# A change to a kernel

A Trainium2 kernel in Tile. Each change is traced through the code before it is run; then its result is given, and at the end why.

## The inputs

From the reference program:

~~~python
D_MODEL = 1024
BATCH = 1
SEQ = 512
DEPTH = 1
N_HEADS = 8
HEAD_DIM = D_MODEL // (2 * N_HEADS)
ATTN_WIDTH = N_HEADS * 2 * HEAD_DIM
ROT_DIM = HEAD_DIM // 4
ROPE_THETA = 500000.0
Q_BLOCK = 128
POOL_WINDOWS = (2, 4, 8, 16)
N_POOL_GROUPS = len(POOL_WINDOWS)
POOL_WIDTH = D_MODEL
POOL_GROUP_DIM = POOL_WIDTH // N_POOL_GROUPS
IN_COLS = POOL_WIDTH + 3 * ATTN_WIDTH + 2 * D_MODEL
N_EXPERTS = 16
EC_CAPACITY_FACTOR = 2
D_FF = ((8 * D_MODEL // 3 + 255) // 256) * 256
RMS_EPS = 1e-6
POS_OFFSET_MAX = 1024
kernel_name = "hybrid_pool_diffattn_ec_moe_encoder"
_drawn_inputs = setup_inputs
def setup_inputs(seed: int = 0) -> dict:
    key = jax.random.key(seed)
    ks = jax.random.split(key, 24)
    f32 = jnp.float32
    nrm = lambda k, shape, fan_in: jax.random.normal(k, shape, f32) * (fan_in ** -0.5)
    x = jax.random.normal(ks[0], (BATCH, SEQ, D_MODEL), f32)
    offsets = jax.random.randint(ks[1], (BATCH, 1), 0, POS_OFFSET_MAX, dtype=jnp.int32)
    positions = offsets + jnp.arange(SEQ, dtype=jnp.int32)[None, :]
    return {
        "x": x,
        "positions": positions,
        "g_mix": 1.0 + 0.02 * jax.random.normal(ks[2], (DEPTH, D_MODEL), f32),
        "w_in": nrm(ks[3], (DEPTH, D_MODEL, IN_COLS), D_MODEL),
        "w_pool_mix": nrm(ks[4], (DEPTH, N_POOL_GROUPS, POOL_GROUP_DIM, POOL_GROUP_DIM), POOL_GROUP_DIM),
        "pool_scale": 1.0 + 0.02 * jax.random.normal(ks[5], (DEPTH, POOL_WIDTH), f32),
        "w_pool_out": nrm(ks[6], (DEPTH, POOL_WIDTH, D_MODEL), POOL_WIDTH),
        "lam_q1": 0.1 * jax.random.normal(ks[7], (DEPTH, HEAD_DIM), f32),
        "lam_k1": 0.1 * jax.random.normal(ks[8], (DEPTH, HEAD_DIM), f32),
        "lam_q2": 0.1 * jax.random.normal(ks[9], (DEPTH, HEAD_DIM), f32),
        "lam_k2": 0.1 * jax.random.normal(ks[10], (DEPTH, HEAD_DIM), f32),
        "g_subln": 1.0 + 0.02 * jax.random.normal(ks[11], (DEPTH, 2 * HEAD_DIM), f32),
        "w_attn_out": nrm(ks[12], (DEPTH, ATTN_WIDTH, D_MODEL), ATTN_WIDTH),
        "w_out": nrm(ks[13], (DEPTH, D_MODEL, D_MODEL), D_MODEL),
        "g_ffn": 1.0 + 0.02 * jax.random.normal(ks[14], (DEPTH, D_MODEL), f32),
        "w_router": nrm(ks[15], (DEPTH, D_MODEL, N_EXPERTS), D_MODEL),
        "w_gate": nrm(ks[16], (DEPTH, N_EXPERTS, D_MODEL, D_FF), D_MODEL),
        "w_up": nrm(ks[17], (DEPTH, N_EXPERTS, D_MODEL, D_FF), D_MODEL),
        "w_down": nrm(ks[18], (DEPTH, N_EXPERTS, D_FF, D_MODEL), D_FF),
        "g_final": 1.0 + 0.02 * jax.random.normal(ks[19], (D_MODEL,), f32),
    }
def setup_inputs(seed=0):
    import zlib
    import numpy as np
    out = dict(_drawn_inputs(seed))
    spreads = {}
    factors = {'g_mix': 2.764,
     'pool_scale': 4.224,
     'lam_k1': 3.179,
     'lam_q2': 6.756,
     'lam_k2': 8.0,
     'g_subln': 4.671,
     'g_ffn': 4.361,
     'g_final': 2.831}
    for name, (base, spread) in spreads.items():
        noise = np.random.default_rng([zlib.crc32(name.encode()), seed]).standard_normal(out[name].shape)
        drawn = base * np.exp(spread * noise) if base else spread * noise
        out[name] = __import__('jax').numpy.asarray(drawn.astype(out[name].dtype))
    for name, factor in factors.items():
        out[name] = (out[name] * factor).astype(out[name].dtype)
    return out
~~~

## The kernel

This version passes the check below. Lines that stand in the diff are not repeated here, as marked.

~~~python
import math
from contextlib import ExitStack
import numpy as np
import concourse.bass as bass
import concourse.tile as tile
from concourse import mybir
from concourse.masks import make_identity
F32 = mybir.dt.float32
F32R = mybir.dt.float32r
I32 = mybir.dt.int32
AF = mybir.ActivationFunctionType
ALU = mybir.AluOpType
AX = mybir.AxisListType
PSUM = bass.MemoryType.PSUM
P = 128
S = 512
D = 1024
KT = D // P
NTT = S // P
NH = 8
HD = 64
F = 2816
FH = F // 2
NF = F // P
NE = 16
CAP = 64
EPS = 1e-6
ROT = 16
LAM_INIT = 0.8 - 0.6 * math.exp(-0.3 * 0)
WINDOWS = (2, 4, 8, 16)
CHUNKS = ((0, 512), (512, 512), (1024, 384))
TWO_PI = 2.0 * math.pi
C1 = 6.28125
# ... lines 34 to 55 stand in the diff
    def split(dst_h, dst_l, src, eng=None, scale=1.0):
        A.activation(dst_h, src, AF.Copy, scale=scale)
        if isinstance(scale, float):
            (eng or V).tensor_tensor(dst_l, src, dst_h.bitcast(F32), op=ALU.subtract)
        else:
            V.scalar_tensor_tensor(dst_l, src, scale, dst_h.bitcast(F32), op0=ALU.mult, op1=ALU.subtract)
    def mm3(ps, lh, ll, rh, rl, first, last):
        T.matmul(ps, lh, rh, start=first, stop=False)
        T.matmul(ps, lh, rl, start=False, stop=False)
# ... lines 65 to 79 stand in the diff
    rbc = p1.tile([P, S], F32, name="rbc")
    rn = p1.tile([P, NTT], F32, name="rn")
# ... lines 82 to 347 stand in the diff
    s2 = ctx.enter_context(pool("s2", side="right"))
    mw = ctx.enter_context(pool("mw", side="right"))
    psM = ctx.enter_context(tc.tile_pool(name="psM", bufs=1, space=PSUM, reuse_waits="tile"))
    def gu():
# ... lines 352 to 368 stand in the diff
        for k in range(KT):
            T.matmul(pl_[:, :NE], xt[:, k], wr[:, k], start=(k == 0), stop=(k == KT - 1))
        V.tensor_reduce(sm[:, 2:3], pl_[:, :NE], axis=AX.X, op=ALU.max)
        V.scalar_tensor_tensor(sm[:, 3:4], sm[:, 2:3], -1.0, rf[:, t:t + 1], op0=ALU.mult, op1=ALU.mult)
        ex = mw.tile([P, NE], F32, name="ex", bufs=2)
# ... lines 374 to 413 stand in the diff
        nslot[0] += 1
        if i < NS1:
            return s1.tile([P, F], F32, name="sl1", bufs=NS1)
        return s2.tile([P, F], F32, name="sl2", bufs=NS2)
# ... lines 418 to 426 stand in the diff
            for k in range(KT):
                w = slot()
                SP.dma_start(w, a[wname][e, k])
                for i, (c0, n) in enumerate(CHUNKS):
# ... lines 431 to 449 stand in the diff
            SP.dma_start(w[:, :2 * D].rearrange("p (f c) -> p f c", f=2), a["w_down"][e, f0 // 2])
# ... lines 451 to 476 stand in the diff
    d = p % HD
    half = ROT // 2
    inv = 500000.0 ** (-np.arange(half) * 2.0 / ROT)
    cv = np.zeros((P, 16), np.float32)
    cv[:, 0] = np.where(d < ROT, inv[d % half], 0)
    cv[:, 1] = np.where(d < half, -2.0, np.where(d < ROT, 2.0, 0.0))
    cv[:, 2] = 1.0
    cv[:, 3:7] = -0.5
    cv[:, 7] = math.pi / 2
    t = np.arange(S)
    border = np.ones((4, 2, PAD), np.float32)
    for g, w in enumerate(WINDOWS):
        cnt = np.clip(t + w // 2, 0, S) - np.clip(t - w // 2, 0, S)
# ... lines 490 to 499 stand in the diff
    def stat(w):
        n = w.shape[1] // P
        return w.reshape(KT, P, n, P).transpose(2, 1, 0, 3).reshape(n, P, D)
    def pk(v):
        return v.reshape(KT, P).T
    return {
        "x": x.reshape(NTT, P, D),
        "xT": x.T.reshape(KT, P, S),
        "positions": i["positions"].reshape(1, S),
        "g_mix": pk(i["g_mix"]),
        "w_c": stat(np.concatenate([w_in[:, :3 * D], w_in[:, 4 * D:]], axis=1)),
        "w_v": w_in[:, 3 * D:4 * D].reshape(2, 4, P, 4, 256).transpose(3, 0, 2, 1, 4).reshape(4, 2, P, D),
        "w_pool_mix": i["w_pool_mix"].reshape(4, 2, P, 256).transpose(0, 2, 1, 3).reshape(4, P, 512),
        "pool_scale": pk(i["pool_scale"]),
        "w_pool_out": stat(i["w_pool_out"].reshape(D, D)),
        "lam_q1": i["lam_q1"].reshape(1, HD),
        "lam_k1": i["lam_k1"].reshape(1, HD),
        "lam_q2": i["lam_q2"].reshape(1, HD),
        "lam_k2": i["lam_k2"].reshape(1, HD),
        "g_subln": i["g_subln"].reshape(P, 1),
        "w_attn_out": stat(i["w_attn_out"].reshape(D, D)),
        "w_out": i["w_out"].reshape(KT, P, D),
        "g_ffn": pk(i["g_ffn"]),
        "w_router": i["w_router"].reshape(KT, P, NE).transpose(1, 0, 2),
        "w_gate": i["w_gate"].reshape(NE, KT, P, F),
        "w_up": i["w_up"].reshape(NE, KT, P, F),
        "w_down": i["w_down"].reshape(NE, NF // 2, 2, P, D).transpose(0, 1, 3, 2, 4),
        "g_final": i["g_final"].reshape(1, D),
    }
def kernel(**inputs):
    import concourse.bacc as _bacc
    from concourse.bass_utils import run_bass_kernel_spmd as _run
    ins = _layout({k: np.asarray(v) for k, v in inputs.items()})
    ins.update(_shape_constants())
    nc = _bacc.Bacc("TRN2", target_bir_lowering=False, num_devices=1)
    arrays, aps = {}, {}
    for name, v in ins.items():
        v = np.ascontiguousarray(v)
        arrays[f"in_{name}_dram"] = v
        aps[name] = nc.dram_tensor(f"in_{name}_dram", v.shape, mybir.dt.from_np(v.dtype), kind="ExternalInput").ap()
    out = nc.dram_tensor("out_0_dram", (NTT, P, D), F32, kind="ExternalOutput").ap()
    with tile.TileContext(nc) as tc:
        block_kernel(tc, aps, out)
    r = _run(nc, [arrays], core_ids=[0])
    return r.results[0]["out_0_dram"].reshape(1, S, D)
~~~

## The check

Each version is built for the chip and then run in the instruction-level simulator with its race detector on. The run must end, and the outputs must be finite and agree with the reference within bounds. A version can fail by a data race, a semaphore race, a deadlock, NaN or inf, wrong values, a read of memory that it has not written, or a refusal by the build. The simulator fills memory that was never written with NaN and refuses most reads of bytes that still belong to an earlier tile. Tile gives a tile its slot at its first write; tiles of one tag take their slots in the order in which the code first writes them, while other ready work may be reordered; a deadlock over slots is found when the kernel is built. The race detector takes semaphore waits and drains, with what follows from them, as order. Queue order serves between TensorE's matmuls and transposes, except in the row-tile case below; on another engine it does not order a compute instruction's write after an earlier compute instruction's read, whatever the distance. It also counts as data races, when nothing orders them, two engines on one PSUM bank and 32-partition quadrant, reads included; two matmuls from different row tiles of one tiling mode into one bank and quadrant; and two Pool instructions in which different Q7 cores both read or both write the same 16 partitions, the cores being counted from each operand's start partition. A wait on an engine's compute instruction covers its earlier compute instructions. Most reads of SBUF or PSUM bytes last written under another tensor's name are refused, padding included.

## Change 1, to the kernel above

~~~diff
--- before.py
+++ after.py
@@ -34,22 +34,21 @@
 C2 = TWO_PI - C1
 MAGIC = 1.5 * 2.0 ** 23
 PAD = 8
+NS1, NS2 = 8, 4
 def block_kernel(tc, a, out):
     nc = tc.nc
     V, A, G, T, SP = nc.vector, nc.scalar, nc.gpsimd, nc.tensor, nc.sync
     ctx = ExitStack()
     def pool(name, bufs=1, **kw):
         return tc.tile_pool(name=name, bufs=bufs, reuse_waits="tile", **kw)
+    def cols(i, n=P):
+        return slice(i * n, (i + 1) * n)
     cst = ctx.enter_context(pool("cst"))
     ident = cst.tile([P, P], F32, name="ident")
-    make_identity(nc, ident)
     cv = cst.tile([P, 16], F32, name="cv")
-    SP.dma_start(cv, a["consts"])
+    gv = cst.tile([P, 2, KT], F32, name="gv")
     invf, sgn2, ones1 = cv[:, 0:1], cv[:, 1:2], cv[:, 2:3]
     neghalf, halfpi = cv[:, 3:7], cv[:, 7:8]
-    gv = cst.tile([P, 3, KT], F32, name="gv")
-    SP.dma_start(gv[:, 0], a["g_mix"])
-    gsl = cst.tile([P, 1], F32, name="gsl")
     def rsqrt(dst, src, tmp, n):
         V.tensor_scalar(tmp, src, 1.0 / n, EPS, op0=ALU.mult, op1=ALU.add)
         G.tensor_tensor(dst, tmp, neghalf[:, 0:dst.shape[-1]], op=ALU.pow)
@@ -65,15 +64,10 @@
         T.matmul(ps, ll, rh, start=False, stop=last)
     wp_cm = pool("wp", side="right")
     wp = wp_cm.__enter__()
-    toggle = [0]
-    def load_w(src, n=D, pool_l=False):
-        raw = wp.tile([P, D], F32, name="wraw", bufs=3)
-        SP.dma_start(raw[:, :n], src)
-        hl = wp.tile([P, 2, D], F32R, name="whl", bufs=3)
-        split(hl[:, 0, :n], hl[:, 1, :n], raw[:, :n], eng=G if pool_l else V)
-        return hl
     p1_cm = pool("p1")
     p1 = p1_cm.__enter__()
+    psA_cm = tc.tile_pool(name="psA", bufs=2, space=PSUM, reuse_waits="tile")
+    psA = psA_cm.__enter__()
     hT = p1.tile([P, 2, KT, S], F32R, name="hT")
     Ct = p1.tile([P, S], F32, name="Ct")
     St = p1.tile([P, S], F32, name="St")
@@ -82,266 +76,396 @@
     nlam = p1.tile([P, 1], F32, name="nlam")
     psc = p1.tile([P, KT], F32, name="psc")
     gs = p1.tile([P, 1], F32, name="gs")
-    psA_cm = tc.tile_pool(name="psA", bufs=2, space=PSUM, reuse_waits="tile")
-    psA = psA_cm.__enter__()
+    msum = p1.tile([P, KT, S], F32, name="msum")
     def bank(tag):
         return psA.tile([P, S], F32, name=tag, tag=tag)
-    w0 = load_w(a["w_c"][0])
+    queue = []
+    loaded = []
+    def load_next():
+        src, n, eng = queue[len(loaded)]
+        raw = wp.tile([P, D], F32, name="wraw", bufs=3)
+        SP.dma_start(raw[:, :n], src)
+        hl = wp.tile([P, 2, D], F32R, name="whl", bufs=3)
+        split(hl[:, 0, :n], hl[:, 1, :n], raw[:, :n], eng=eng)
+        loaded.append(hl)
+    taken = [0]
+    def weights(ahead=2):
+        i = taken[0]
+        taken[0] += 1
+        while len(loaded) <= min(i + ahead, len(queue) - 1):
+            load_next()
+        return loaded[i]
+    def add_w(src, n=D, eng=None):
+        queue.append((src, n, eng))
+    def acc_k(ps, w, xh, xl):
+        for k in range(KT):
+            mm3(ps, w[:, 0, cols(k)], w[:, 1, cols(k)], xh(k), xl(k), k == 0, k == KT - 1)
+            if k % 2 == 1:
+                yield
+    def hmul(ps, w):
+        return acc_k(ps, w, lambda k: hT[:, 0, k], lambda k: hT[:, 1, k])
+    def run(gen):
+        for _ in gen:
+            pass
+    GROUPS = (3, 2, 1, 0)
+    for g in GROUPS:
+        for j in range(2):
+            add_w(a["w_c"][2 * g + j])
+            if g != 3 and j == 1:
+                add_w(a["w_pool_mix"][g + 1], 512)
+    add_w(a["w_c"][8])
+    add_w(a["w_pool_mix"][0], 512)
+    add_w(a["w_c"][16])
+    add_w(a["w_v"][0, 0])
+    add_w(a["w_v"][0, 1])
+    def plan(h):
+        t = []
+        if h + 1 < NH:
+            t += [("q", h + 1), ("k", h + 1)]
+            if h % 2 == 1:
+                t.append(("v", (h + 1) // 2))
+        t += [("pool", 2 * h), ("pool", 2 * h + 1)] if h < 4 else [("ga", h - 4)]
+        return t
+    for h in range(NH):
+        for kind, i in plan(h):
+            if kind == "q":
+                add_w(a["w_c"][8 + i], eng=G)
+            elif kind == "k":
+                add_w(a["w_c"][16 + i], eng=G)
+            elif kind == "v":
+                add_w(a["w_v"][i, 0])
+                add_w(a["w_v"][i, 1])
+            elif kind == "pool":
+                add_w(a["w_c"][24 + i], eng=G)
+                add_w(a["w_pool_out"][i])
+            else:
+                add_w(a["w_c"][32 + i])
+    add_w(a["w_c"][36])
+    add_w(a["w_c"][37])
+    for d in range(KT):
+        add_w(a["w_attn_out"][d])
+        if d < 2:
+            add_w(a["w_c"][38 + d])
+    for k in range(KT):
+        add_w(a["w_out"][k])
+    mo = {}
+    def mo_tile(key):
+        mo[key] = p1.tile([P, 2, S], F32R, name="mo", bufs=10)
+        return mo[key]
     with pool("st", side="right") as st:
+        load_next()
+        SP.dma_start(gv[:, 0], a["g_mix"])
+        SP.dma_start(cv, a["consts"])
+        w0 = weights(0)
+        sc0 = psA.tile([P, 2, S], F32, name="sc")
         for k in range(KT):
-            xk = st.tile([P, S], F32, name="xk", bufs=4)
+            xk = st.tile([P, S], F32, name="xk", bufs=5)
             SP.dma_start(xk, a["xT"][k])
             split(hT[:, 0, k], hT[:, 1, k], xk, scale=gv[:, 0, k:k + 1])
-        SP.dma_start(psc, a["pool_scale"])
-        SP.dma_start(gsl, a["g_subln"])
-        V.tensor_scalar(psc, psc, 0.5, None, op0=ALU.mult)
-        V.tensor_scalar(gs, gsl, (1.0 - LAM_INIT) * 0.5, None, op0=ALU.mult)
+        load_next()
+        run(hmul(sc0[:, 0], w0))
         ss = st.tile([P, NTT], F32, name="ss")
         sst = st.tile([P, NTT], F32, name="sst")
-        for t in range(NTT):
-            xn = st.tile([P, D], F32, name="xn", bufs=2)
+        xns = []
+        for t in range(NTT):
+            xn = st.tile([P, D], F32, name="xn", bufs=4)
             SP.dma_start(xn, a["x"][t])
+            xns.append(xn)
+        w1 = weights(1)
+        make_identity(nc, ident)
+        for t in range(NTT):
             junk = st.tile([P, D], F32, name="junk", bufs=1)
-            A.activation(junk, xn, AF.Square, accum_out=ss[:, t:t + 1])
+            A.activation(junk, xns[t], AF.Square, accum_out=ss[:, t:t + 1])
         rsqrt(rn, ss, sst, D)
+        run(hmul(sc0[:, 1], w1))
         pr = bank("at")
         for t in range(NTT):
-            T.transpose(pr[:, t * P:(t + 1) * P], rn[:, t:t + 1].to_broadcast([P, P]), ident)
+            T.transpose(pr[:, cols(t)], rn[:, t:t + 1].to_broadcast([P, P]), ident)
         A.copy(rbc, pr)
-        lv = st.tile([P, 4, HD], F32, name="lv")
-        for i, n in enumerate(("lam_q1", "lam_k1", "lam_q2", "lam_k2")):
-            SP.dma_start(lv[:, i], a[n].to_broadcast([P, HD]))
-        lj = st.tile([P, 2, HD], F32, name="lj")
-        ls = st.tile([P, 2], F32, name="ls")
-        V.tensor_tensor(lj[:, 0], lv[:, 0], lv[:, 1], op=ALU.mult)
-        V.tensor_tensor(lj[:, 1], lv[:, 2], lv[:, 3], op=ALU.mult)
-        V.tensor_reduce(ls, lj, axis=AX.X, op=ALU.add)
-        le = st.tile([P, 2], F32, name="le")
-        A.activation(le, ls, AF.Exp)
-        V.scalar_tensor_tensor(nlam, le[:, 1:2], -LAM_INIT, le[:, 0:1], op0=ALU.add, op1=ALU.subtract)
-        pi = st.tile([P, S], I32, name="pi")
-        SP.dma_start(pi, a["positions"].to_broadcast([P, S]))
-        pf = st.tile([P, S], F32, name="pf")
-        V.tensor_copy(pf, pi)
-        ang = st.tile([P, S], F32, name="ang")
-        V.tensor_scalar(ang, pf, invf, None, op0=ALU.mult)
-        nt = st.tile([P, S], F32, name="nt")
-        V.tensor_scalar(nt, ang, 1.0 / TWO_PI, MAGIC, op0=ALU.mult, op1=ALU.add)
-        V.tensor_scalar(nt, nt, -MAGIC, None, op0=ALU.add)
-        V.scalar_tensor_tensor(ang, nt, -C1, ang, op0=ALU.mult, op1=ALU.add)
-        V.scalar_tensor_tensor(ang, nt, -C2, ang, op0=ALU.mult, op1=ALU.add)
-        sh = st.tile([P, S], F32, name="sh")
-        ch = st.tile([P, S], F32, name="ch")
-        A.activation(sh, ang, AF.Sin, scale=0.5)
-        V.scalar_tensor_tensor(ang, ang, -1.0, ang, op0=ALU.mult, op1=ALU.max)
-        A.activation(ch, ang, AF.Sin, scale=-0.5, bias=halfpi)
-        V.scalar_tensor_tensor(St, sh, sgn2, ch, op0=ALU.mult, op1=ALU.mult)
-        V.tensor_tensor(St, St, rbc, op=ALU.mult)
-        V.tensor_tensor(sh, sh, sh, op=ALU.mult)
-        V.tensor_scalar(sh, sh, -2.0, 1.0, op0=ALU.mult, op1=ALU.add)
-        V.tensor_tensor(Ct, sh, rbc, op=ALU.mult)
-    def ctile(w):
-        ps = bank("ip")
-        for k in range(KT):
-            c = slice(k * P, (k + 1) * P)
-            mm3(ps, w[:, 0, c], w[:, 1, c], hT[:, 0, k], hT[:, 1, k], k == 0, k == KT - 1)
-        return ps
-    mix = []
-    with pool("pl", side="right") as pl:
+        pl_cm = pool("pl", side="right")
+        pl = pl_cm.__enter__()
         bd = pl.tile([P, 4, 2, PAD], F32, name="bd")
         SP.dma_start(bd, a["border"])
-        for g, w in enumerate(WINDOWS):
-            pooled = pl.tile([P, 2, 2, S], F32R, name="pooled", bufs=2)
-            wm = load_w(a["w_pool_mix"][g], n=512)
+        SP.dma_start(psc, a["pool_scale"])
+        V.tensor_scalar(psc, psc, 0.5, None, op0=ALU.mult)
+        pooled = {}
+        def windows(g, sc):
+            w = WINDOWS[g]
+            pooled[g] = pl.tile([P, 2, 2, S], F32R, name="pooled", bufs=2)
+            n = S + 2 * PAD
             for j in range(2):
-                ct = 2 * g + j
-                ps = ctile(w0 if ct == 0 else load_w(a["w_c"][ct]))
-                u = pl.tile([P, S + 2 * PAD], F32, name="u", bufs=2)
+                u = pl.tile([P, n], F32, name="u", bufs=2)
                 V.memset(u[:, 0:PAD], 0.0)
                 V.memset(u[:, S + PAD:], 0.0)
-                V.tensor_tensor(u[:, PAD:S + PAD], ps, rbc, op=ALU.mult)
-                n = S + 2 * PAD
-                cur, lo, hi = u, 0, n
-                sh_ = 1
-                first = True
-                while sh_ < w:
-                    nx = pl.tile([P, n], F32, name="sw", bufs=3)
-                    if first:
+                V.tensor_tensor(u[:, PAD:S + PAD], sc[:, j], rbc, op=ALU.mult)
+                cur, lo, hi, d = u, 0, n, 0
+                while (1 << d) < w:
+                    nx = pl.tile([P, n], F32, name="sw", bufs=2)
+                    if d == 0:
                         V.tensor_tensor(nx[:, 1:n], cur[:, 0:n - 1], cur[:, 1:n], op=ALU.add)
-                        lo, hi = 1, n
-                        first = False
+                        lo = 1
                     else:
-                        d = sh_ // 2
-                        V.tensor_tensor(nx[:, lo + d:hi - d], cur[:, lo:hi - 2 * d], cur[:, lo + 2 * d:hi],
+                        q = 1 << (d - 1)
+                        V.tensor_tensor(nx[:, lo + q:hi - q], cur[:, lo:hi - 2 * q], cur[:, lo + 2 * q:hi],
                                         op=ALU.add)
-                        lo, hi = lo + d, hi - d
+                        lo, hi = lo + q, hi - q
                     cur = nx
-                    sh_ *= 2
+                    d += 1
                 for b, o in ((0, PAD), (1, S)):
                     V.tensor_tensor(cur[:, o:o + PAD], cur[:, o:o + PAD], bd[:, g, b], op=ALU.mult)
                 pq = pl.tile([P, S], F32, name="pq", bufs=2)
                 V.scalar_tensor_tensor(pq, cur[:, PAD:S + PAD], 1.0 / w, u[:, PAD:S + PAD],
                                        op0=ALU.mult, op1=ALU.subtract)
-                split(pooled[:, 0, j], pooled[:, 1, j], pq)
+                split(pooled[g][:, 0, j], pooled[g][:, 1, j], pq)
+        def mix(g):
+            wm = weights()
             for c in range(2):
                 ps = bank("ip")
                 for k in range(2):
                     o = slice(k * 256 + c * P, k * 256 + c * P + P)
-                    mm3(ps, wm[:, 0, o], wm[:, 1, o], pooled[:, 0, k], pooled[:, 1, k], k == 0, k == 1)
-                mt = p1.tile([P, 2, S], F32R, name="mo", bufs=10)
+                    mm3(ps, wm[:, 0, o], wm[:, 1, o], pooled[g][:, 0, k], pooled[g][:, 1, k], k == 0, k == 1)
+                mt = mo_tile(("mix", 2 * g + c))
                 split(mt[:, 0], mt[:, 1], ps, scale=psc[:, 2 * g + c:2 * g + c + 1])
-                mix.append(mt)
-    def kproj(w, xs):
-        ps = bank("ip")
-        for k in range(KT):
-            c = slice(k * P, (k + 1) * P)
-            mm3(ps, w[:, 0, c], w[:, 1, c], xs[k][:, 0], xs[k][:, 1], k == 0, k == KT - 1)
-        return ps
-    def gate(ct, pool_):
-        ps = ctile(load_w(a["w_c"][ct]))
-        z = pool_.tile([P, S], F32, name="gz", bufs=1)
-        V.tensor_tensor(z, ps, rbc, op=ALU.mult)
-        A.activation(z, z, AF.Tanh, scale=0.5)
-        return z
-    msum = p1.tile([P, KT, S], F32, name="msum")
-    def pool_out(d):
-        z = gate(24 + d, p1)
-        ps = kproj(load_w(a["w_pool_out"][d]), mix)
-        V.scalar_tensor_tensor(msum[:, d], z, 1.0, ps, op0=ALU.add, op1=ALU.mult)
-    MASK = list(range(8, 16)) + list(range(8)) + list(range(16, 32))
-    oT = []
-    with pool("at", side="right") as at:
-        def rope_proj(ct, tag):
-            ps = ctile(load_w(a["w_c"][ct], pool_l=True))
-            shf = at.tile([P, S], F32, name="shf", bufs=1)
-            V.stream_shuffle(shf, ps, MASK)
-            t1 = at.tile([P, S], F32, name="t1", bufs=1)
-            V.tensor_tensor(t1, ps, Ct, op=ALU.mult)
-            G.tensor_tensor(shf, shf, St, op=ALU.mult)
-            V.tensor_tensor(t1, t1, shf, op=ALU.add)
-            hl = at.tile([P, 2, S], F32R, name=tag, bufs=2)
-            split(hl[:, 0], hl[:, 1], t1)
-            return hl
-        def v_proj(pair):
-            ws = [load_w(a["w_v"][pair, i]) for i in range(2)]
-            vt = at.tile([P, 2, NTT, 256], F32R, name="vt", bufs=2)
+        def tables():
+            SP.dma_start(gs, a["g_subln"])
+            V.tensor_scalar(gs, gs, (1.0 - LAM_INIT) * 0.5, None, op0=ALU.mult)
+            lv = st.tile([P, 4, HD], F32, name="lv")
+            for i, n in enumerate(("lam_q1", "lam_k1", "lam_q2", "lam_k2")):
+                SP.dma_start(lv[:, i], a[n].to_broadcast([P, HD]))
+            lj = st.tile([P, 2, HD], F32, name="lj")
+            ls = st.tile([P, 2], F32, name="ls")
+            V.tensor_tensor(lj[:, 0], lv[:, 0], lv[:, 1], op=ALU.mult)
+            V.tensor_tensor(lj[:, 1], lv[:, 2], lv[:, 3], op=ALU.mult)
+            V.tensor_reduce(ls, lj, axis=AX.X, op=ALU.add)
+            le = st.tile([P, 2], F32, name="le")
+            pi, ang, nt, sh, ch = (st.tile([P, S], F32, name="xk", bufs=5) for _ in range(5))
+            pi = pi.bitcast(I32)
+            SP.dma_start(pi, a["positions"].to_broadcast([P, S]))
+            V.tensor_copy(ang, pi)
+            V.tensor_scalar(ang, ang, invf, None, op0=ALU.mult)
+            V.tensor_scalar(nt, ang, 1.0 / TWO_PI, MAGIC, op0=ALU.mult, op1=ALU.add)
+            V.tensor_scalar(nt, nt, -MAGIC, None, op0=ALU.add)
+            V.scalar_tensor_tensor(ang, nt, -C1, ang, op0=ALU.mult, op1=ALU.add)
+            V.scalar_tensor_tensor(ang, nt, -C2, ang, op0=ALU.mult, op1=ALU.add)
+            A.activation(sh, ang, AF.Sin, scale=0.5)
+            V.scalar_tensor_tensor(ang, ang, -1.0, ang, op0=ALU.mult, op1=ALU.max)
+            A.activation(ch, ang, AF.Sin, scale=-0.5, bias=halfpi)
+            A.activation(le, ls, AF.Exp)
+            V.scalar_tensor_tensor(nlam, le[:, 1:2], -LAM_INIT, le[:, 0:1], op0=ALU.add, op1=ALU.subtract)
+            V.scalar_tensor_tensor(St, sh, sgn2, ch, op0=ALU.mult, op1=ALU.mult)
+            V.tensor_tensor(St, St, rbc, op=ALU.mult)
+            V.tensor_tensor(sh, sh, sh, op=ALU.mult)
+            V.tensor_scalar(sh, sh, -2.0, 1.0, op0=ALU.mult, op1=ALU.add)
+            V.tensor_tensor(Ct, sh, rbc, op=ALU.mult)
+        windows(3, sc0)
+        for g in GROUPS[1:]:
+            sc = psA.tile([P, 2, S], F32, name="sc")
+            for j in range(2):
+                run(hmul(sc[:, j], weights()))
+            windows(g, sc)
+            mix(g + 1)
+            if g == 1:
+                tables()
+        MASK = list(range(8, 16)) + list(range(8)) + list(range(16, 32))
+        at_cm = pool("at", side="right")
+        wq = weights()
+        psq = bank("ip")
+        run(hmul(psq, wq))
+        mix(0)
+        pl_cm.__exit__(None, None, None)
+    at = at_cm.__enter__()
+    def rope(ps, tag):
+        shf = at.tile([P, S], F32, name="tmp", bufs=2)
+        V.stream_shuffle(shf, ps, MASK)
+        t1 = at.tile([P, S], F32, name="tmp", bufs=2)
+        V.tensor_tensor(t1, ps, Ct, op=ALU.mult)
+        G.tensor_tensor(shf, shf, St, op=ALU.mult)
+        V.tensor_tensor(t1, t1, shf, op=ALU.add)
+        hl = at.tile([P, 2, S], F32R, name=tag, bufs=2)
+        split(hl[:, 0], hl[:, 1], t1)
+        return hl
+    qk, vts, gz = {}, {}, {}
+    def task(kind, i):
+        if kind in ("q", "k"):
+            w = weights()
+            ps = bank("ip")
+            yield from hmul(ps, w)
+            qk[kind, i] = rope(ps, kind)
+        elif kind == "v":
+            ws = (weights(1), weights(1))
+            vt = vts[i] = at.tile([P, 2, NTT, 256], F32R, name="vt", bufs=2)
             for t in range(NTT):
                 ps = bank("ip")
                 for k in range(KT):
-                    w, kk = ws[k // 4], k % 4
-                    c = slice(kk * 256, kk * 256 + 256)
-                    ts_ = slice(t * P, (t + 1) * P)
-                    mm3(ps[:, :256], hT[:, 0, k, ts_], hT[:, 1, k, ts_], w[:, 0, c], w[:, 1, c],
+                    w, c = ws[k // 4], cols(k % 4, 256)
+                    mm3(ps[:, :256], hT[:, 0, k, cols(t)], hT[:, 1, k, cols(t)], w[:, 0, c], w[:, 1, c],
                         k == 0, k == KT - 1)
+                    if k % 4 == 3:
+                        yield
                 split(vt[:, 0, t], vt[:, 1, t], ps[:, :256], scale=rn[:, t:t + 1])
-            return vt
-        def attention(h, q, k, vt):
-            o = at.tile([P, S], F32, name="o", bufs=1)
-            for hf in range(2):
-                aT = at.tile([P, 2, NTT, 256], F32R, name="aT", bufs=2)
-                for qq in range(2):
-                    qs = slice((2 * hf + qq) * P, (2 * hf + qq + 1) * P)
-                    sc = psA.tile([P, 2, S], F32, name="sc")
-                    for m in range(2):
-                        r = slice(m * HD, (m + 1) * HD)
-                        mm3(sc[:, m], q[r, 0, qs], q[r, 1, qs], k[r, 0], k[r, 1], True, True)
-                    sm = at.tile([P, 8], F32, name="sm", bufs=4)
-                    V.tensor_reduce(sm[:, 0:2], sc, axis=AX.X, op=ALU.max)
-                    V.tensor_scalar(sm[:, 2:4], sm[:, 0:2], -0.125, None, op0=ALU.mult)
-                    e = at.tile([P, 2, S], F32, name="e", bufs=2)
-                    for m in range(2):
-                        A.activation(e[:, m], sc[:, m], AF.Exp, bias=sm[:, 2 + m:3 + m], scale=0.125,
-                                     accum_out=sm[:, 4 + m:5 + m])
-                    V.reciprocal(sm[:, 6:8], sm[:, 4:6])
-                    V.tensor_scalar(sm[:, 7:8], sm[:, 7:8], nlam, None, op0=ALU.mult)
-                    V.tensor_scalar(e[:, 1], e[:, 1], sm[:, 7:8], None, op0=ALU.mult)
-                    V.scalar_tensor_tensor(e[:, 0], e[:, 0], sm[:, 6:7], e[:, 1], op0=ALU.mult, op1=ALU.add)
-                    tp = bank("at")
-                    for c in range(NTT):
-                        T.transpose(tp[:, c * P:(c + 1) * P], e[:, 0, c * P:(c + 1) * P], ident)
-                    o_ = slice(qq * P, qq * P + P)
-                    split(aT[:, 0, :, o_], aT[:, 1, :, o_], tp.rearrange("p (c q) -> p c q", c=NTT))
-                po = bank("at")
-                for c in range(NTT):
-                    vs = slice((h % 2) * P, (h % 2) * P + P)
-                    mm3(po[:, :256], vt[:, 0, c, vs], vt[:, 1, c, vs], aT[:, 0, c], aT[:, 1, c],
-                        c == 0, c == NTT - 1)
-                A.copy(o[:, hf * 256:hf * 256 + 256], po[:, :256])
-            o2 = at.tile([P, S], F32, name="o2", bufs=1)
-            A.activation(o2, o, AF.Square)
-            pst = bank("at")
-            for t in range(NTT):
-                T.matmul(pst[:, t:t + 1], o2[:, t * P:(t + 1) * P], ones1, start=True, stop=True)
-            rs = at.tile([P, 2, NTT], F32, name="rs", bufs=2)
-            rsqrt(rs[:, 0], pst[:, 0:NTT], rs[:, 1], P)
-            pr = bank("at")
-            for t in range(NTT):
-                T.transpose(pr[:, t * P:(t + 1) * P], rs[:, 0, t:t + 1].to_broadcast([P, P]), ident)
-            V.scalar_tensor_tensor(o, o, gs, pr, op0=ALU.mult, op1=ALU.mult)
-            ot = p1.tile([P, 2, S], F32R, name="mo", bufs=10)
-            split(ot[:, 0], ot[:, 1], o)
-            oT.append(ot)
-        qk = (rope_proj(8, "q"), rope_proj(16, "k"))
-        vt = v_proj(0)
-        for h in range(NH):
-            nxt = None
-            attention(h, *qk, vt)
-            if h < 4:
-                pool_out(2 * h)
-                pool_out(2 * h + 1)
-            if h + 1 < NH:
-                if h % 2 == 1:
-                    vt = v_proj((h + 1) // 2)
-                qk = (rope_proj(8 + h + 1, "q"), rope_proj(16 + h + 1, "k"))
+        elif kind in ("pool", "ga"):
+            w = weights()
+            ps = bank("ip")
+            yield from hmul(ps, w)
+            z = p1.tile([P, S], F32, name="gz", bufs=6)
+            V.tensor_tensor(z, ps, rbc, op=ALU.mult)
+            A.activation(z, z, AF.Tanh, scale=0.5)
+            if kind == "ga":
+                gz[i] = z
+                return
+            w = weights()
+            ps = bank("ip")
+            yield from acc_k(ps, w, lambda k: mo["mix", k][:, 0], lambda k: mo["mix", k][:, 1])
+            V.scalar_tensor_tensor(msum[:, i], z, 1.0, ps, op0=ALU.add, op1=ALU.mult)
+    UNITS = {"q": 4, "k": 4, "v": 8, "pool": 8, "ga": 4}
+    def chain(tasks):
+        for kind, i in tasks:
+            yield from task(kind, i)
+    qk["q", 0] = rope(psq, "q")
+    run(task("k", 0))
+    run(task("v", 0))
+    def scores(h, qt):
+        q, k = qk["q", h], qk["k", h]
+        sc = psA.tile([P, 2, S], F32, name="sc")
+        for lq, lk in ((0, 0), (0, 1), (1, 0)):
+            for m in range(2):
+                r = cols(m, HD)
+                T.matmul(sc[:, m], q[r, lq, cols(qt)], k[r, lk], start=(lq + lk == 0), stop=(lq == 1))
+        sm = at.tile([P, 8], F32, name="sm", bufs=4)
+        V.tensor_reduce(sm[:, 0:2], sc, axis=AX.X, op=ALU.max)
+        V.tensor_scalar(sm[:, 2:4], sm[:, 0:2], -0.125, None, op0=ALU.mult)
+        e = at.tile([P, 2, S], F32, name="e", bufs=2)
+        for m in range(2):
+            A.activation(e[:, m], sc[:, m], AF.Exp, bias=sm[:, 2 + m:3 + m], scale=0.125,
+                         accum_out=sm[:, 4 + m:5 + m])
+        V.reciprocal(sm[:, 6:8], sm[:, 4:6])
+        V.tensor_scalar(sm[:, 7:8], sm[:, 7:8], nlam, None, op0=ALU.mult)
+        V.tensor_scalar(e[:, 1], e[:, 1], sm[:, 7:8], None, op0=ALU.mult)
+        V.scalar_tensor_tensor(e[:, 0], e[:, 0], sm[:, 6:7], e[:, 1], op0=ALU.mult, op1=ALU.add)
+        return e
+    def transposes(e, aT, qq):
+        tp = bank("at")
+        for c in range(NTT):
+            T.transpose(tp[:, cols(c)], e[:, 0, cols(c)], ident)
+        split(aT[:, 0, :, cols(qq)], aT[:, 1, :, cols(qq)], tp.rearrange("p (c q) -> p c q", c=NTT))
+    def values(h, aT, o, hf):
+        vt = vts[h // 2]
+        po = bank("at")
+        for c in range(NTT):
+            vs = cols(h % 2)
+            mm3(po[:, :256], vt[:, 0, c, vs], vt[:, 1, c, vs], aT[:, 0, c], aT[:, 1, c], c == 0, c == NTT - 1)
+        A.copy(o[:, cols(hf, 256)], po[:, :256])
+    def subln_stats(o):
+        o2 = at.tile([P, S], F32, name="tmp", bufs=2)
+        A.activation(o2, o, AF.Square)
+        pst = bank("at")
+        for t in range(NTT):
+            T.matmul(pst[:, t:t + 1], o2[:, cols(t)], ones1, start=True, stop=True)
+        rs = at.tile([P, 2, NTT], F32, name="rs", bufs=2)
+        rsqrt(rs[:, 0], pst[:, 0:NTT], rs[:, 1], P)
+        return rs
+    def subln(h, o, rs):
+        pr = bank("at")
+        for t in range(NTT):
+            T.transpose(pr[:, cols(t)], rs[:, 0, t:t + 1].to_broadcast([P, P]), ident)
+        V.scalar_tensor_tensor(o, o, gs, pr, op0=ALU.mult, op1=ALU.mult)
+        ot = mo_tile(("o", h))
+        split(ot[:, 0], ot[:, 1], o)
+    prev = None
+    for h in range(NH):
+        tasks = plan(h)
+        units = sum(UNITS[k] for k, _ in tasks)
+        gen = chain(tasks)
+        state = [0, 0]
+        def fill():
+            state[0] += 1
+            want = (units * state[0] + 8) // 9
+            while state[1] < want:
+                state[1] += 1
+                if next(gen, 0) == 0:
+                    break
+        o = at.tile([P, S], F32, name="o", bufs=2)
+        aTs = [at.tile([P, 2, NTT, 256], F32R, name="aT", bufs=2) for _ in range(2)]
+        e0 = scores(h, 0)
+        fill()
+        if prev:
+            rs = subln_stats(prev[1])
+        e1 = scores(h, 1)
+        fill()
+        transposes(e0, aTs[0], 0)
+        fill()
+        if prev:
+            subln(*prev, rs)
+        e2 = scores(h, 2)
+        fill()
+        transposes(e1, aTs[0], 1)
+        fill()
+        e3 = scores(h, 3)
+        values(h, aTs[0], o, 0)
+        fill()
+        transposes(e2, aTs[1], 0)
+        fill()
+        transposes(e3, aTs[1], 1)
+        fill()
+        values(h, aTs[1], o, 1)
+        fill()
+        run(gen)
+        prev = (h, o)
+    rs = subln_stats(prev[1])
+    run(task("ga", 4))
+    subln(*prev, rs)
+    run(task("ga", 5))
+    at_cm.__exit__(None, None, None)
     mg_cm = pool("mg", side="right")
     mgp = mg_cm.__enter__()
     mg = []
     for d in range(KT):
-        z = gate(32 + d, p1)
-        ps = kproj(load_w(a["w_attn_out"][d]), oT)
+        w = weights()
+        ps = bank("ip")
+        run(acc_k(ps, w, lambda k: mo["o", k][:, 0], lambda k: mo["o", k][:, 1]))
         t1 = mgp.tile([P, S], F32, name="mt", bufs=2)
-        V.scalar_tensor_tensor(t1, z, 1.0, ps, op0=ALU.add, op1=ALU.mult)
+        V.scalar_tensor_tensor(t1, gz[d], 1.0, ps, op0=ALU.add, op1=ALU.mult)
         V.tensor_tensor(t1, t1, msum[:, d], op=ALU.add)
         m = mgp.tile([P, 2, S], F32R, name=f"m{d}")
         split(m[:, 0], m[:, 1], t1)
         mg.append(m)
+        if d < 2:
+            run(task("ga", 6 + d))
     psA_cm.__exit__(None, None, None)
     p1_cm.__exit__(None, None, None)
     po_ = ctx.enter_context(pool("post"))
     x1 = po_.tile([P, NTT, D], F32, name="x1")
     acc = po_.tile([P, NTT, D], F32, name="acc")
-    before = po_.tile([P, NTT, S], F32, name="before")
+    tie = po_.tile([P, P], F32, name="tie")
     slots = po_.tile([P, 2 * CAP], F32, name="slots")
     wr = po_.tile([P, KT, NE], F32, name="wr")
     aff = po_.tile([P, NTT, NE], F32, name="aff")
     rf = po_.tile([P, NTT], F32, name="rf")
     for t in range(NTT):
         SP.dma_start(acc[:, t], a["x"][t])
-    SP.dma_start(before, a["before"])
+    SP.dma_start(tie, a["tie"])
     SP.dma_start(slots, a["slots"])
     SP.dma_start(wr, a["w_router"])
     SP.dma_start(gv[:, 1], a["g_ffn"])
-    NS1, NS2 = 7, 4
     s1 = ctx.enter_context(pool("s1"))
     with tc.tile_pool(name="psW", bufs=1, space=PSUM, reuse_waits="tile") as psW:
         pw = [[psW.tile([P, S], F32, name=f"pw{t}{n}") for n in range(2)] for t in range(NTT)]
         last = []
         for k in range(KT):
-            w = load_w(a["w_out"][k])
+            w = weights()
             if k < KT - 2:
                 todo = [(t, k, w) for t in range(NTT)]
             else:
                 last.append(w)
                 todo = [(t, KT - 2 + j, last[j]) for t in range(NTT) for j in range(2)] if k == KT - 1 else []
             for t, kk, ww in todo:
-                ts_ = slice(t * P, (t + 1) * P)
                 for n in range(2):
-                    c = slice(n * S, (n + 1) * S)
-                    mm3(pw[t][n], mg[kk][:, 0, ts_], mg[kk][:, 1, ts_], ww[:, 0, c], ww[:, 1, c],
+                    c = cols(n, S)
+                    mm3(pw[t][n], mg[kk][:, 0, cols(t)], mg[kk][:, 1, cols(t)], ww[:, 0, c], ww[:, 1, c],
                         kk == 0, kk == KT - 1)
                 if kk == KT - 1:
                     for n in range(2):
-                        c = slice(n * S, (n + 1) * S)
+                        c = cols(n, S)
                         V.tensor_tensor(x1[:, t, c], pw[t][n], acc[:, t, c], op=ALU.add)
     mg_cm.__exit__(None, None, None)
     wp_cm.__exit__(None, None, None)
@@ -352,17 +476,28 @@
         return psM.tile([P, S], F32, name="gu", bufs=6)
     def mx():
         return psM.tile([P, S], F32, name="mx", bufs=2)
+    def act_tile():
+        return mw.tile([P, FH], F32, name="act", bufs=1)
+    def tr_tile():
+        return mw.tile([P, FH // P, P], F32, name="hT2", bufs=1)
+    cmp_ = mw.tile([P, S], F32, name="cmp")
+    def count(dst, src, thr, op):
+        V.tensor_scalar(cmp_[:, :src.shape[-1]], src, thr, None, op0=op, op1=ALU.add, accum_out=dst)
+    def ties(dst, src, thr):
+        V.scalar_tensor_tensor(cmp_[:, :P], src, thr, tie, op0=ALU.is_equal, op1=ALU.mult, accum_out=dst)
+    def col(e, t):
+        return aff[:, t, e:e + 1]
+    pb0 = mx()
+    rk0 = mw.tile([P, NTT, 5], F32, name="rk0")
     for t in range(NTT):
-        sq = mw.tile([P, D], F32, name="sq")
         sm = mw.tile([P, 8], F32, name="smr", bufs=2)
-        A.activation(sq, x1[:, t], AF.Square, accum_out=sm[:, 0:1])
+        A.activation(act_tile()[:, :D], x1[:, t], AF.Square, accum_out=sm[:, 0:1])
         rsqrt(rf[:, t:t + 1], sm[:, 0:1], sm[:, 1:2], D)
-        xt = mw.tile([P, KT, P], F32, name="xt", bufs=2)
+        xt = tr_tile()
         for hf in range(2):
             pt = gu()
             for j in range(4):
-                k = 4 * hf + j
-                T.transpose(pt[:, j * P:(j + 1) * P], x1[:, t, k * P:(k + 1) * P], ident)
+                T.transpose(pt[:, cols(j)], x1[:, t, cols(4 * hf + j)], ident)
             V.tensor_tensor(xt[:, 4 * hf:4 * hf + 4], pt.rearrange("p (k t) -> p k t", k=4),
                             gv[:, 1, 4 * hf:4 * hf + 4].unsqueeze(2).to_broadcast([P, 4, P]), op=ALU.mult)
         pl_ = gu()
@@ -374,40 +509,51 @@
         A.activation(ex, pl_[:, :NE], AF.Exp, bias=sm[:, 3:4], scale=rf[:, t:t + 1], accum_out=sm[:, 4:5])
         V.reciprocal(sm[:, 5:6], sm[:, 4:5])
         V.tensor_scalar(aff[:, t], ex, sm[:, 5:6], None, op0=ALU.mult)
-    def route(e):
+        T.transpose(pb0[:, cols(t)], col(0, t).to_broadcast([P, P]), ident)
+        for i in range(t):
+            count(rk0[:, i, t:t + 1], pb0[:, cols(t)], col(0, i), ALU.is_gt)
+            count(rk0[:, t, i:i + 1], pb0[:, cols(i)], col(0, t), ALU.is_ge)
+        count(rk0[:, t, t:t + 1], pb0[:, cols(t)], col(0, t), ALU.is_gt)
+        ties(rk0[:, t, 4:5], pb0[:, cols(t)], col(0, t))
+    def rank(e):
         pb = mx()
         for t in range(NTT):
-            T.transpose(pb[:, t * P:(t + 1) * P], aff[:, t, e:e + 1].to_broadcast([P, P]), ident)
-        rk = mw.tile([P, 3, NTT], F32, name="rk", bufs=2)
-        for t in range(NTT):
-            j1 = mw.tile([P, S], F32, name="j1", bufs=1)
-            V.tensor_scalar(j1, pb, aff[:, t, e:e + 1], None, op0=ALU.is_gt, op1=ALU.add,
-                            accum_out=rk[:, 0, t:t + 1])
-            j2 = mw.tile([P, S], F32, name="j1", bufs=1)
-            V.scalar_tensor_tensor(j2, pb, aff[:, t, e:e + 1], before[:, t], op0=ALU.is_equal, op1=ALU.mult,
-                                   accum_out=rk[:, 1, t:t + 1])
-        V.tensor_tensor(rk[:, 2], rk[:, 0], rk[:, 1], op=ALU.add)
+            T.transpose(pb[:, cols(t)], col(e, t).to_broadcast([P, P]), ident)
+        rk = mw.tile([P, NTT, 5], F32, name="rk", bufs=2)
+        V.memset(rk, 0.0)
+        for t in range(NTT):
+            if t:
+                count(rk[:, t, 0:1], pb[:, :t * P], col(e, t), ALU.is_ge)
+            count(rk[:, t, 1:2], pb[:, t * P:], col(e, t), ALU.is_gt)
+            ties(rk[:, t, 2:3], pb[:, cols(t)], col(e, t))
+        return rk
+    def route(e, rk):
+        r = mw.tile([P, NTT], F32, name="r", bufs=2)
+        V.tensor_reduce(r, rk, axis=AX.X, op=ALU.add)
         gm = mw.tile([P, NTT, CAP], F32, name="gm", bufs=1)
         ga = mw.tile([P, NTT, 2 * CAP], F32, name="ga", bufs=1)
         for t in range(NTT):
-            V.tensor_scalar(gm[:, t], slots[:, :CAP], rk[:, 2, t:t + 1], rf[:, t:t + 1],
+            V.tensor_scalar(gm[:, t], slots[:, :CAP], r[:, t:t + 1], rf[:, t:t + 1],
                             op0=ALU.is_equal, op1=ALU.mult)
-            V.tensor_scalar(ga[:, t], slots, rk[:, 2, t:t + 1], aff[:, t, e:e + 1],
-                            op0=ALU.is_equal, op1=ALU.mult)
+        for t in range(NTT):
+            V.tensor_scalar(ga[:, t], slots, r[:, t:t + 1], col(e, t), op0=ALU.is_equal, op1=ALU.mult)
+        xs = mw.tile([P, KT, CAP], F32, name="xs", bufs=2)
         px = mx()
-        for k in range(KT):
-            for t in range(NTT):
-                T.matmul(px[:, k * CAP:(k + 1) * CAP], x1[:, t, k * P:(k + 1) * P], gm[:, t],
-                         start=(t == 0), stop=(t == NTT - 1))
-        xs = mw.tile([P, KT, CAP], F32, name="xs", bufs=2)
-        V.tensor_tensor(xs, px.rearrange("p (k s) -> p k s", k=KT),
-                        gv[:, 1].unsqueeze(2).to_broadcast([P, KT, CAP]), op=ALU.mult)
+        for hf in range(2):
+            hs = slice(4 * hf, 4 * hf + 4)
+            for k in range(4 * hf, 4 * hf + 4):
+                for t in range(NTT):
+                    T.matmul(px[:, cols(k, CAP)], x1[:, t, cols(k)], gm[:, t], start=(t == 0), stop=(t == NTT - 1))
+            V.tensor_tensor(xs[:, hs], px[:, cols(hf, 256)].rearrange("p (k s) -> p k s", k=4),
+                            gv[:, 1, hs].unsqueeze(2).to_broadcast([P, 4, CAP]), op=ALU.mult)
+        return xs, ga
+    def route_v(ga):
         pv = mx()
         for t in range(NTT):
-            T.transpose(pv[:, t * P:(t + 1) * P], ga[:, t], ident)
+            T.transpose(pv[:, cols(t)], ga[:, t], ident)
         vv = mw.tile([P, S], F32, name="vv", bufs=2)
         V.tensor_copy(vv, pv)
-        return xs, vv
+        return vv
     nslot = [0]
     def slot():
         i = nslot[0] % (NS1 + NS2)
@@ -418,9 +564,9 @@
     def colpair(ps, n, lhsT, r0, r1, first, last):
         T.matmul(ps[0:CAP, :n], lhsT, r0, start=first, stop=last)
         T.matmul(ps[CAP:, :n], lhsT, r1, start=first, stop=last)
-    cur = route(0)
+    cur = route(0, rk0)
     for e in range(NE):
-        xs, vv = cur
+        xs, ga = cur
         proj = []
         for wname in ("w_gate", "w_up"):
             ps = [gu() for _ in CHUNKS]
@@ -431,19 +577,20 @@
                     colpair(ps[i], n, xs[:, k], w[:, c0:c0 + n], w[:, FH + c0:FH + c0 + n],
                             k == 0, k == KT - 1)
             proj.append(ps)
-        if e + 1 < NE:
-            cur = route(e + 1)
-        act = mw.tile([P, FH], F32, name="act", bufs=1)
+        vv = route_v(ga)
+        act = act_tile()
         for i, (c0, n) in enumerate(CHUNKS):
             A.activation(act[:, c0:c0 + n], proj[0][i][:, :n], AF.Silu)
             V.tensor_tensor(act[:, c0:c0 + n], act[:, c0:c0 + n], proj[1][i][:, :n], op=ALU.mult)
-        hT2 = mw.tile([P, FH // P, P], F32, name="hT2", bufs=1)
+        hT2 = tr_tile()
         for j0 in range(0, FH // P, 4):
             n = min(4, FH // P - j0)
             pt = mx()
             for j in range(n):
-                T.transpose(pt[:, j * P:(j + 1) * P], act[:, (j0 + j) * P:(j0 + j + 1) * P], ident)
+                T.transpose(pt[:, cols(j)], act[:, cols(j0 + j)], ident)
             A.copy(hT2[:, j0:j0 + n], pt[:, :n * P].rearrange("p (j q) -> p j q", j=n))
+        if e + 1 < NE:
+            cur = route(e + 1, rank(e + 1))
         pd = mx()
         for f0 in range(0, NF, 2):
             w = slot()
@@ -451,26 +598,26 @@
             for j in range(2):
                 f = f0 + j
                 half, ft = divmod(f, FH // P)
-                colpair(pd, S, hT2[:, ft, half * CAP:(half + 1) * CAP],
+                colpair(pd, S, hT2[:, ft, cols(half, CAP)],
                         w[:, j * D:j * D + S], w[:, j * D + S:(j + 1) * D], f == 0, f == NF - 1)
         y = mw.tile([P, S], F32, name="y", bufs=1)
         A.copy(y, pd)
         for t in range(NTT):
             for n in range(2):
-                pc = mx()
-                r = slice(n * CAP, (n + 1) * CAP)
-                T.matmul(pc, vv[r, t * P:(t + 1) * P], y[r], start=True, stop=True)
-                c = slice(n * S, (n + 1) * S)
+                pc = mx() if e + 1 < NE else gu()
+                r = cols(n, CAP)
+                T.matmul(pc, vv[r, cols(t)], y[r], start=True, stop=True)
+                c = cols(n, S)
                 V.tensor_tensor(acc[:, t, c], (x1 if e == 0 else acc)[:, t, c], pc, op=ALU.add)
-    gf = mw.tile([P, D], F32, name="gf")
-    SP.dma_start(gf, a["g_final"].to_broadcast([P, D]))
-    fs = mw.tile([P, 3, NTT], F32, name="fs")
-    for t in range(NTT):
-        sq = mw.tile([P, D], F32, name="sq")
-        A.activation(sq, acc[:, t], AF.Square, accum_out=fs[:, 0, t:t + 1])
-        rsqrt(fs[:, 2, t:t + 1], fs[:, 0, t:t + 1], fs[:, 1, t:t + 1], D)
-        V.scalar_tensor_tensor(acc[:, t], acc[:, t], fs[:, 2, t:t + 1], gf, op0=ALU.mult, op1=ALU.mult)
-        SP.dma_start(out[t], acc[:, t])
+            if e == NE - 1:
+                if t == 0:
+                    gf = slot()[:, :D]
+                    SP.dma_start(gf, a["g_final"].to_broadcast([P, D]))
+                    fs = mw.tile([P, 3, NTT], F32, name="fs")
+                A.activation(x1[:, t], acc[:, t], AF.Square, accum_out=fs[:, 0, t:t + 1])
+                rsqrt(fs[:, 2, t:t + 1], fs[:, 0, t:t + 1], fs[:, 1, t:t + 1], D)
+                V.scalar_tensor_tensor(acc[:, t], acc[:, t], fs[:, 2, t:t + 1], gf, op0=ALU.mult, op1=ALU.mult)
+                SP.dma_start(out[t], acc[:, t])
     ctx.close()
 def _shape_constants():
     p = np.arange(P)
@@ -490,10 +637,9 @@
         r = np.float32(w) / cnt.astype(np.float32)
         border[g, 0], border[g, 1] = r[:PAD], r[S - PAD:]
     border = np.broadcast_to(border, (P,) + border.shape).copy()
-    tok = np.arange(NTT)[None, :, None] * P + p[:, None, None]
-    before = (t[None, None, :] < tok).astype(np.float32)
+    tie = (p[None, :] < p[:, None]).astype(np.float32)
     slots = np.broadcast_to(np.concatenate([np.arange(CAP)] * 2).astype(np.float32), (P, 2 * CAP)).copy()
-    return {"consts": cv, "border": border, "before": before, "slots": slots}
+    return {"consts": cv, "border": border, "tie": tie, "slots": slots}
 def _layout(i):
     x = i["x"].reshape(S, D)
     w_in = i["w_in"].reshape(D, -1)
~~~

### Trace

1. Hunks in diff order.
 - Head: `NS1` becomes 8, `cols` is added, `gv` shrinks to `[P, 2, KT]`, `gsl` goes, and the `make_identity` and `cv` loads move.
 - `load_w` gives way to `queue`, `load_next` and `weights`, on tags `wraw` and `whl` (3 each).
 - `psA` opens earlier. `msum` moves up. `mo` tiles go into a dict.
 - Front end: `sc0` takes the first projections, `xk` has 5 bufs, `xn` 4 and `sw` 2. `tables()` puts its temporaries in `xk`. Groups run 3, 2, 1, 0.
 - Attention becomes generators with `fill`. `gz` has 6 bufs, `o` 2 and `tmp` 2. The `scores` matmuls interleave m.
 - Tail: `before` becomes `tie`, with `rk0`, `rank`, `route`, `route_v`, shared `act`/`hT2` tiles, `gu()` for the last `pc`, and the final norm inside the expert loop.

2. Does the queue order match the takes? Queue: w_c 6, 7; 4, 5, mix3; 2, 3, mix2; 0, 1, mix1; 8, mix0, 16, v00, v01. Takes: `w0`, `w1`; then for g=2 two projections and `mix(3)`, for g=1 two and `mix(2)`, for g=0 two and `mix(1)`; then `wq`, `mix(0)`, k0, v0. They agree. Later takes follow `plan(h)` on both sides; a pool task takes 24+i, then `w_pool_out[i]`. The tail is 36, 37, attn 0, 38, attn 1, 39, attn 2 to 7, then w_out, and `run(task("ga", 6 + d))` after attn d matches.

3. Can a prefetch need a `whl` slot whose reader is emitted later? `weights()` at i loads through i+2, the slot of i-1. Start: 0 and 1 are loaded, `weights(1)` at 1 adds 2, and i=2 adds 3 and 4 after both `hmul` runs. For v, the first `weights(1)` at i loads at most i+1 and the second i+2; i-1 is spent. The following take, i+2, loads i+4, the slot of i+1, after the whole v task. `chain` runs tasks one after another, so yields never leave an older weight unread. At w_out, k=5 already loads the last one, and `last` holds 6 and 7. No cycle.

4. PSUM in `psA`: `ip` 2, `at` 2 and `sc` 2×2 make 8 banks. Is there a slot deadlock at `psq`? `psq` holds one `ip` buffer through `mix(0)`, and `mix(0)` opens two `ip` tiles in turn. Its reader `rope(psq, "q")` writes `at`, which can lie over `pl`. Slots come from a free pool at first write, so c=0 takes the other buffer, `split` frees it, and c=1 takes it again. Strict rotation could make a cycle; a free pool does not.

5. `scores`: m=0 uses partitions 0-63 and m=1 64-127, two row tiles. `sc[:, m]` is 2 KiB, so each m has its own bank. Does `start` of one group clear the other's bits? Per the Trainium skill's PSUM page the clear covers one bank on the written quadrants, so the interleaved groups are independent, and each bank receives only one row tile.

6. Slots in attention. `e` has 2: e2 follows `transposes(e0)` and e3 follows `transposes(e1)`. aT of h+1 waits for `values(h)`, already emitted. `mo` has 10: eight mix tiles plus o0 and o1; o2 is the eleventh, emitted in h=3 before pool 6 and 7 finish reading mix. Those pool tasks need q4, k4, v2, `wraw`, `whl`, `tmp`, `ip` and `gz`. q4 needs q2 free, which needs the scores of h=2, not o2's split; v2 needs vts[0], last read by `values(1)`. Other ready work may pass the waiting split, so it closes.

7. `gz`: ga 0 to 5 fill six buffers; d=0 reads `gz[0]` before ga 6, and d=1 reads `gz[1]` before ga 7. `fill`: yields are None, so `next(gen, 0) == 0` holds only at exhaustion, and `run(gen)` empties the rest before h+1 reads q and k.

8. Space in the attention phase, bytes per partition. wp: 3×4096 + 3×8192 = 36864. p1: hT 32768, Ct/St/rbc 6144, msum 16384, mo 40960, gz 12288, four small tiles 128: 108672. at: tmp 4096, q 8192, k 8192, vt 16384, aT 16384, e 8192, o 4096, sm 128, rs 64: 65728. cst: 640. Total 211904 against about 212,800, so about 900 remain. It fits, narrowly. st plus pl is about 61 KiB, less than at.

9. Expert phase: cst 640, post 34592, s1 8×11264 = 90112, s2 45056, mw about 27232: near 197600, fits. While `wp` and `mg` (36 KiB each) live beside `post` and s1, the sum is also near 195 KiB.

10. Front end. `sw` with 2: each level reads `cur` and writes the other buffer; `pq` reads the last. For w=16, lo ends at 8 and hi at 521, covering 8:520. `pooled` with 2: `windows(1)` needs pooled[3] free, and `mix(3)` precedes it. `tables` takes five `xk` tiles, each written before read (`pi` by DMA, `ang`, `nt`, `sh`, `ch`). `ident` is made before the `pr` transposes, `cv` is loaded before `rsqrt`, and `psc` is halved before any `mix`.

11. Is `rk0` fully written? At t the loop writes [i,t] and [t,i] for i<t, then [t,t] and [t,4]: 4×3 + 4 + 4 = 20 of 20. Values: an earlier tile counts `is_ge`, a later one `is_gt`, its own `is_gt` plus equal times `tie` with column < row. That is the old rank. `rank(e)` memsets columns 0 to 4, then fills 0 to 2; for t=0 column 0 stays 0. The sums are exact small integers.

12. VectorE reads `pb0` and the lower half of `px` while TensorE later writes other columns of that bank. These are one tensor each, and Tile serializes two engines on one bank of a tensor. In `px` each k-group ends before the next `start`, so cleared bits harm nothing.

13. `mx` with 2 in expert e: pv, pt three times, pb, px, pd, pc. Each is consumed before the second after it. `ga` with one buffer: `route_v` for e precedes `route(e + 1)`. `xs` and `vv` have two.

14. Last expert: eight `pc` over six `gu` buffers, freed by the act reads. A reused bank waits for the VectorE add. `x1[:, t]` as Square's output follows its last matmul reads. `gf` takes slot 432 mod 12 = 0 and is read only after its DMA. `act_tile()[:, :D]` is 1024 of 1408; `xt[:, k]` reads only the eight planes written. VectorE compares have at most one PSUM tensor.

15. No fault was established. The riskiest accesses are the third `ip` tile beside `psq`, closed by free-pool allocation in step 4, and the margin of about 900 bytes in step 8. The weight order, closed by the `add_w` and `plan` listing, is sound. Forecast: a pass, with a build-time slot deadlock or lack of space as the remaining doubts.

Verdict before the run: it passes the check (chance of passing: 80 in 100).

### Result

The version passed the check.

## Why change 1 passed

A near version deadlocked:

~~~text
DeadlockException: Deadlock detected!
Tile gz_3619 (needed by I-3620, InstTensorTensor from kernel.py::311) is waiting for a slot of tag 'gz' (without tag= or offset=, a tile's tag is its name) of pool 'p1' (bufs=5); all of that tag's slots are held by gz_2741, gz_3117, gz_3374, gz_3487, gz_3565.
Tile ip_3679 (needed by I-3680, InstMatmult from kernel.py::62) is waiting for a slot of tag 'ip' (without tag= or offset=, a tile's tag is its name) of pool 'psA' (bufs=2); all of that tag's slots are held by ip_3573, ip_3637.
[cut]
~~~

From that version to this one:

~~~diff
--- before.py
+++ after.py
@@ -126,6 +126,4 @@
                 t.append(("v", (h + 1) // 2))
         t += [("pool", 2 * h), ("pool", 2 * h + 1)] if h < 4 else [("ga", h - 4)]
-        if h == NH - 1:
-            t += [("ga", d) for d in range(4, 6)]
         return t
     for h in range(NH):
@@ -143,8 +141,10 @@
             else:
                 add_w(a["w_c"][32 + i])
+    add_w(a["w_c"][36])
+    add_w(a["w_c"][37])
     for d in range(KT):
-        if d >= 6:
-            add_w(a["w_c"][32 + d])
         add_w(a["w_attn_out"][d])
+        if d < 2:
+            add_w(a["w_c"][38 + d])
     for k in range(KT):
         add_w(a["w_out"][k])
@@ -276,7 +276,7 @@
     at = at_cm.__enter__()
     def rope(ps, tag):
-        shf = at.tile([P, S], F32, name="shf", bufs=1)
+        shf = at.tile([P, S], F32, name="tmp", bufs=2)
         V.stream_shuffle(shf, ps, MASK)
-        t1 = at.tile([P, S], F32, name="t1", bufs=1)
+        t1 = at.tile([P, S], F32, name="tmp", bufs=2)
         V.tensor_tensor(t1, ps, Ct, op=ALU.mult)
         G.tensor_tensor(shf, shf, St, op=ALU.mult)
@@ -308,5 +308,5 @@
             ps = bank("ip")
             yield from hmul(ps, w)
-            z = p1.tile([P, S], F32, name="gz", bufs=5)
+            z = p1.tile([P, S], F32, name="gz", bufs=6)
             V.tensor_tensor(z, ps, rbc, op=ALU.mult)
             A.activation(z, z, AF.Tanh, scale=0.5)
@@ -357,5 +357,5 @@
         A.copy(o[:, cols(hf, 256)], po[:, :256])
     def subln_stats(o):
-        o2 = at.tile([P, S], F32, name="o2", bufs=1)
+        o2 = at.tile([P, S], F32, name="tmp", bufs=2)
         A.activation(o2, o, AF.Square)
         pst = bank("at")
@@ -413,7 +413,7 @@
         prev = (h, o)
     rs = subln_stats(prev[1])
-    run(task("ga", 6))
+    run(task("ga", 4))
     subln(*prev, rs)
-    run(task("ga", 7))
+    run(task("ga", 5))
     at_cm.__exit__(None, None, None)
     mg_cm = pool("mg", side="right")
@@ -430,4 +430,6 @@
         split(m[:, 0], m[:, 1], t1)
         mg.append(m)
+        if d < 2:
+            run(task("ga", 6 + d))
     psA_cm.__exit__(None, None, None)
     p1_cm.__exit__(None, None, None)
~~~

The easiest place to break was the gate tiles. `gz[i] = z` keeps each one until `V.scalar_tensor_tensor(t1, gz[d], 1.0, ps, ...)` in the merge loop, and that merge also needs an `ip` bank.

Rule, from the message and the code: a gate's slot is freed only after its last read, so at most `bufs` gates can be held before the first merge.

In the passing version, `plan(h)` makes ga 0 to 3 in h = 4 to 7, and `run(task("ga", 4))` and `run(task("ga", 5))` follow. That is six tiles on `name="gz", bufs=6`. `run(task("ga", 6 + d))` stands after merge d, so ga 6 follows the read of `gz[0]` and ga 7 that of `gz[1]`.

The near version put ga 4 and 5 into the last plan and ran ga 6 and 7 before the merge: eight held gates on five slots. Its message shows five `gz` tiles held and `gz_3619` waiting. The blocked write leaves that gate's bank unread; likely the two held `ip` tiles are the banks of ga 5 and ga 6, so no bank is left for what would lead to the merge. No program was built.

There the queue also placed `w_c[38]` after six `w_attn_out` entries, while ga 6 took its weights first: a second mismatch, not run. Here the `add_w` order agrees with the takes.

On a chip. No chip run of this version is shown, and a pass in the simulator leaves that open.

The trace in hindsight. The forecast was right. Step 7 decided it: "ga 0 to 5 fill six buffers", with ga 6 after the read of `gz[0]` and ga 7 after that of `gz[1]`; step 2 closed the weight order. Recounted: the attention phase's 211904 bytes and about 900 spare, the 20 `rk0` entries, and slot 432 mod 12 = 0 all hold. No conclusion of a step is false; in step 8 `st` plus `pl` come to 61568 bytes, about 60 KiB rather than 61, still less than `at`. Step 15 ranked the third `ip` tile beside `psq` and the space margin as riskiest; the result settles that this build found neither a slot deadlock there nor lack of space. Step 4 rested on free-pool allocation, and step 6 on other ready work passing a waiting `split`; the run agrees with both. No step leaned on left-out lines.

To carry over. When tiles are produced early and read in a later loop, count those held before the first read against `bufs`, and check that this read does not need a PSUM bank held by a producer waiting for a slot.
